# A change to a kernel

A Trainium2 kernel in Tile. Each change is traced through the code before it is run; then its result is given, and at the end why.

## The inputs

From the reference program:

~~~python
D_MODEL = 1024
BATCH = 1
SEQ = 256
DEPTH = 1
GRID_W = 64
CTX_LEN = 256
NA_HEADS = 8
NA_HEAD_DIM = 64
NA_WIDTH = NA_HEADS * NA_HEAD_DIM
NA_KH = 8
NA_KW = 16
DN_HEADS = 8
DN_DK = 64
DN_DV = 64
DN_QK_W = DN_HEADS * DN_DK
DN_WIDTH = DN_HEADS * DN_DV
DN_CONV_W = 2 * DN_QK_W + DN_WIDTH
DN_CHUNK = 64
CONV_K = 3
ROPE_BASE = 10000.0
EPS = 1e-6
PROJ_WIDTH = 4 * NA_WIDTH + DN_CONV_W + DN_WIDTH + 4 * DN_HEADS + 2 * D_MODEL
DEPTH_2 = 2
CHUNK = 64
SGU_GROUPS = 4
SGU_GROUP_DIM = 64
SGU_WIDTH = SGU_GROUPS * SGU_GROUP_DIM
SGU_BLOCK = 128
RET_HEADS = 4
RET_KDIM = 64
RET_VDIM = 64
POOL_WINDOWS = (2, 4, 8, 16)
POOL_GROUP_DIM = 64
POOL_WIDTH = 4 * POOL_GROUP_DIM
MLA_HEADS = 4
MLA_Q_RANK = 256
MLA_KV_RANK = 128
MLA_NOPE_DIM = 64
MLA_ROPE_DIM = 32
MLA_V_DIM = 64
Q_BLOCK = 128
N_BRANCH = 4
BRANCH_WIDTH = 256
D_FF = 2816
PLE_DIM = 256
ALPHA = (2 * DEPTH_2) ** 0.25
BETA = (8 * DEPTH_2) ** -0.25
LN_EPS = 1e-5
RMS_EPS = 1e-6
GN_EPS = 1e-5
IN_COLS = sum(IN_SIZES)
def setup_inputs(seed=0):
    out = dict(first_inputs(seed))
    for name, value in second_inputs(seed + 1).items():
        if name != "x":
            out[name + "_2"] = value
    return out
def setup_inputs(seed=0):
    import zlib
    import numpy as np
    out = dict(_drawn_inputs(seed))
    spreads = {}
    factors = {'ctx': 4.095,
     'mod_b': 8.0,
     'norm_w': 8.0,
     'na_q_norm': 8.0,
     'na_k_norm': 8.0,
     'na_rpb': 8.0,
     'dn_A_log': 2.939,
     'dn_norm_w': 8.0,
     'sgu_ln_g_2': 8.0,
     'sgu_ln_b_2': 8.0,
     'sgu_b_2': 3.332,
     'pool_scale_2': 5.162,
     'mla_q_norm_2': 8.0,
     'mla_kv_norm_2': 8.0}
    for name, (base, spread) in spreads.items():
        noise = np.random.default_rng([zlib.crc32(name.encode()), seed]).standard_normal(out[name].shape)
        drawn = base * np.exp(spread * noise) if base else spread * noise
        out[name] = jnp.asarray(drawn.astype(out[name].dtype))
    for name, factor in factors.items():
        out[name] = (out[name] * factor).astype(out[name].dtype)
    return out
~~~

## The kernel

This version passes the check below. Parts that the changes do not touch are left out, as marked.

~~~python
from contextlib import ExitStack
import concourse.bass as bass
import concourse.tile as tile
from concourse import mybir
FP32 = mybir.dt.float32
F32R = mybir.dt.float32r
I32 = mybir.dt.int32
ACT = mybir.ActivationFunctionType
ALU = mybir.AluOpType
AX = mybir.AxisListType
PSUM = bass.MemoryType.PSUM
D = 1024
T = 256
F = 2816
NF = F // 128
ALPHA = 4.0 ** 0.25
# ... lines 17 to 56 left out
COLS = {}
# ... lines 58 to 67 left out
NCOLS = _cols()
# ... lines 69 to 73 left out
class Kernel:
    def __init__(self, tc, ins, out, upto=None):
        self.tc, self.nc, self.i, self.out, self.upto = tc, tc.nc, ins, out, upto
        self.st = ExitStack()
        self.count, self.low = 0, "v"
        self.hold = []
    def pool(self, name, bufs=1, stack=None, **kw):
        return (stack or self.st).enter_context(self.tc.tile_pool(name=name, bufs=bufs, **kw))
    def load(self, key, part=0, parts=1, get=None):
        n = BW // parts
        raw = get()[:, 0:n] if get else self.raw_p.tile([128, n], FP32, tag="raw", name="raw")
        self.nc.sync.dma_start(out=raw, in_=self.i["W"][INDEX[key], :, part * n:(part + 1) * n])
        return raw
    def parts(self, raw, n, room=None):
# ... lines 88 to 90 left out
            h = self.h_p.tile([128, n], F32R, tag="wh", name="wh")
# ... lines 92 to 101 left out
    def block(self, key, part=0, parts=1, room=None):
        return self.parts(self.load(key, part, parts), BW // parts, room)
    def blockv(self, key, pat, **kw):
        h, lo = self.block(key)
        return h.rearrange(pat, **kw), lo.rearrange(pat, **kw)
    def halves(self, key, k, get=None):
        raw = get() if get else None
# ... lines 109 to 113 left out
    def mm3(self, out, a, b, first, last):
        mm = self.nc.tensor.matmul
        mm(out=out, lhsT=a[0], rhs=b[0], start=first, stop=False)
        mm(out=out, lhsT=a[0], rhs=b[1], start=False, stop=False)
        mm(out=out, lhsT=a[1], rhs=b[0], start=False, stop=last)
    def split(self, h, lo, src):
        self.nc.scalar.copy(out=h, in_=src)
        self.nc.vector.tensor_tensor(out=lo, in0=src, in1=h, op=ALU.subtract)
    def col(self, name, n=0):
        o, _ = COLS[name]
        return self.cols[:, o + n:o + n + 1]
    def cols_of(self, name):
        o, w = COLS[name]
        return self.cols[:, o:o + w]
    def bank(self, n=512):
        return self.st_p.tile([128, n], FP32, tag="st", name="ps")
    def pow_(self, out, x, mul, add):
        nc = self.nc
        nc.vector.tensor_scalar(out=out, in0=x, scalar1=mul, scalar2=add, op0=ALU.mult, op1=ALU.add)
        shape = list(out.shape)
        e = self.mhalf[0:shape[0], 0:1]
        if len(shape) == 3:
            e = e.unsqueeze(2)
        nc.gpsimd.tensor_tensor(out=out, in0=out, in1=e.to_broadcast(shape), op=ALU.pow)
    def run(self):
        nc = self.nc
# ... lines 140 to 156 stand in the diff
    def first(self, st):
        nc, I = self.nc, self.i
        acc_p, na_p = self.pool("acc1", 2, st, space=PSUM), self.pool("na1", 2, st, space=PSUM)
        self.raw_p, self.h_p, self.l_p = (self.pool(n, b, st) for n, b in (("raw1", 3), ("wh1", 4), ("wl1", 4)))
        one = self.pool("one1", 1, st)
        early_st = ExitStack()
        early = self.pool("early", 1, early_st, side="right")
        def tag(name, n, bufs, pool=one):
            def get(dt=FP32):
                return pool.tile([128, n], dt, tag=name, bufs=bufs, name=name)
# ... lines 167 to 173 stand in the diff
            return a
        def acc():
            return acc_p.tile([128, 512], FP32, tag="acc", name="acc")
        def nab(n=512):
            return na_p.tile([128, n], FP32, tag="na", name="nab")
        cT = one.tile([128, 8, 2], FP32, name="cT")
        nc.sync.dma_start(out=cT, in_=I["cT"])
        self.load_constants()
        rows = A16().rearrange("p (s d) -> p s d", s=4)
        sc = one.tile([128, 8, 2], FP32, name="sc")
        nc.scalar.activation(out=sc, in_=cT, func=ACT.Tanh, scale=0.5)
        nc.vector.scalar_tensor_tensor(out=sc, in0=sc, scalar=1.0, in1=cT, op0=ALU.add, op1=ALU.mult)
        nc.vector.tensor_scalar(out=sc, in0=sc, scalar1=0.5, scalar2=None, op0=ALU.mult)
        cs = one.tile([128, 8, 4], F32R, name="cs")
        nc.vector.tensor_copy(out=cs[:, :, 0:2], in_=sc)
# ... lines 189 to 196 stand in the diff
                    w = raw()
                    for k in range(2):
                        kk = 2 * kb + k
                        nc.tensor.matmul(out=ps[0:2, :], lhsT=sc[:, kk, :], rhs=w[:, k * 512:k * 512 + 512], start=(kk == 0), stop=(kk == 7))
# ... lines 201 to 207 left out
        def over_rms(n):
            ss = small(1, "ss")
            nc.scalar.activation(out=Q8()[:, 0:1024], in_=rows[:, n, :], func=ACT.Square, accum_out=ss)
# ... lines 211 to 213 left out
        modc = one.tile([128, 2, 8, 2], FP32, name="modc")
        def room():
            for get in (L4, QT4, L4, P4, L4, N4, L4, L4, KT8, NV8, X8, Q8):
# ... lines 217 to 226 left out
        for c in range(4):
# ... lines 228 to 231 left out
            for _ in mod_part(c, ps, lambda: next(blocks)):
                pass
            r = T2()[0:4, :]
            nc.scalar.copy(out=r, in_=ps[0:4, :])
            ps = self.bank()
            for q in range(4):
                nc.tensor.matmul(out=ps[:, 2 * q:2 * q + 2], lhsT=r[:, q * 128:(q + 1) * 128], rhs=sel4, start=True, stop=True)
            dst = modc[:, c // 2, (c % 2) * 4:(c % 2) * 4 + 4, :]
            nc.vector.tensor_tensor(out=dst, in0=ps[:, 0:8].rearrange("p (q s) -> p q s", s=2),
                                    in1=self.cols_of("mod_b")[:, c * 4:c * 4 + 4].unsqueeze(2).to_broadcast([128, 4, 2]), op=ALU.add)
        nc.sync.dma_start(out=rows[:, 2:4, :], in_=I["ctx"].rearrange("(t p) d -> p t d", p=128))
        nc.vector.scalar_tensor_tensor(out=modc[:, 1], in0=modc[:, 1], scalar=1.0,
                                       in1=self.cols_of("norm_w").unsqueeze(2).to_broadcast([128, 8, 2]), op0=ALU.add, op1=ALU.mult)
        o, w = C1["maskf"][0], C1["freq"][0] - C1["rope"][0]
        c1 = one.tile([128, 256 + w], FP32, name="c1")
        nc.sync.dma_start(out=c1[:, 0:256], in_=I["c1"][:, 128:384])
        nc.sync.dma_start(out=c1[:, 256:], in_=I["c1"][:, C1["rope"][0]:C1["freq"][0]])
        cc = {"trif": c1[:, 0:128], "trib": c1[:, 128:256]}
# ... lines 250 to 256 stand in the diff
        nc.sync.dma_start(out=mk[:, 0:256], in_=I["c1"][:, o:o + 256])
        for n in range(2):
# ... lines 259 to 271 stand in the diff
            xh, xl = xT[s]
            for g in range(2):
                for t in range(2):
                    ps = self.bank().rearrange("p (k t) -> p k t", k=4)
                    for k in range(4):
                        nc.tensor.transpose(ps[:, k, :], rows[:, 2 * s + t, (g * 4 + k) * 128:(g * 4 + k + 1) * 128], self.ident)
# ... lines 278 to 285 left out
                    sl = (slice(None), slice(g * 4, g * 4 + 4), slice(t * 128, t * 128 + 128))
                    nc.vector.tensor_copy(out=xh[sl], in_=v)
                    nc.vector.tensor_tensor(out=xl[sl], in0=v, in1=xh[sl], op=ALU.subtract)
        modulated(0, T2)
        def form_a(ps, key, ns=1):
# ... lines 291 to 293 left out
            for s in range(ns):
                for k, w in hv:
                    self.mm3(ps[:, s, :], w, (xT[s][0][:, k, :], xT[s][1][:, k, :]), k == 0, k == 7)
# ... lines 297 to 384 left out
        def l2rows(ps, mul, add, dst, rope_t):
# ... lines 386 to 392 left out
            s2 = rope[:, rope_t, 1].rearrange("p (g a b) -> p g a b", g=2, a=2)
# ... lines 394 to 414 left out
        ps = acc().rearrange("p (s t) -> p s t", s=2)
# ... lines 416 to 419 left out
        nc.scalar.copy(out=baT[0:32], in_=ps[0:32])
        ps = self.bank()
# ... lines 422 to 430 left out
        z, u, s1, s2, q1 = scratch(5)
# ... lines 432 to 453 left out
        ps = self.bank()
# ... lines 455 to 479 left out
        ps = self.bank()
# ... lines 481 to 698 left out
        st = [[step(d, n) for d in range(2)] for n in range(4)]
# ... lines 700 to 712 left out
        def od_part(d, t, get):
            po, tl = self.bank(), slice(t * 128, (t + 1) * 128)
# ... lines 715 to 728 left out
        for t in range(2):
# ... lines 730 to 734 left out
            nc.vector.tensor_tensor(out=hs(o), in0=hs(o), in1=ss.unsqueeze(2).to_broadcast([128, 8, 64]), op=ALU.mult)
# ... lines 736 to 738 left out
        weights2 = [self.pool(n, b, side="right") for n, b in (("raw2", 3), ("wh2", 4), ("wl2", 4))]
        yacc = X8().rearrange("p (m t) -> p m t", m=8)
        def gates(name, dst, m):
            ps = acc().rearrange("p (e t) -> p e t", e=2)
# ... lines 743 to 745 left out
        def branch(name, mb, u):
            ps = acc().rearrange("p (e t) -> p e t", e=2)
            hv = list(self.halves((name, mb), 4))
            for mm in range(2):
                sl = slice(mm * 128, (mm + 1) * 128)
                for k, w in hv:
                    self.mm3(ps[:, mm, :], (w[0][:, sl], w[1][:, sl]), (u[0][:, k, :], u[1][:, k, :]), k == 0, k == 3)
            return ps
        zd = QT4().rearrange("p (m t) -> p m t", m=4)
        def z_dn():
# ... lines 756 to 773 stand in the diff
        una = NV8(F32R).rearrange("p (a j t) -> p a j t", a=2, j=4)
        una = (una[:, 0], una[:, 1])
        zn = N4().rearrange("p (m t) -> p m t", m=4)
        for m in range(0, 4, 2):
            zm = zn[:, m:m + 2, :]
            z_tiles("z_na", m, zm)
            sl = slice(m, m + 2)
            nc.vector.tensor_tensor(out=zm, in0=zm, in1=oT[:, sl, :], op=ALU.mult)
            self.split(una[0][:, sl, :], una[1][:, sl, :], zm)
        self.low = "vp"
        g0 = mod_gate(0)
        for m in range(0, 8, 2):
            gates("g_na", yacc[:, m:m + 2, :], m)
            next(g0)
        next(g0)
        g1 = mod_gate(1)
        for mb in range(4):
            ps = branch("o_na", mb, una)
            sl = slice(2 * mb, 2 * mb + 2)
            nc.vector.scalar_tensor_tensor(out=yacc[:, sl, :], in0=yacc[:, sl, :], scalar=1.0, in1=ps, op0=ALU.add, op1=ALU.mult)
            next(g1)
        next(g1)
# ... lines 796 to 802 left out
        udn = Q8(F32R).rearrange("p (a j t) -> p a j t", a=2, j=4)
        udn = (udn[:, 0], udn[:, 1])
        self.split(udn[0], udn[1], odT)
        yb = B16(F32R).rearrange("p (a m t) -> p a m t", a=2, m=8)
        yh, yl = yb[:, 0], yb[:, 1]
        for mb in range(4):
            ps = branch("o_dn", mb, udn)
            sl = slice(2 * mb, 2 * mb + 2)
            a = T2().rearrange("p (e t) -> p e t", e=2)
            nc.vector.scalar_tensor_tensor(out=a, in0=gd[:, sl, :], scalar=1.0, in1=ps, op0=ALU.add, op1=ALU.mult)
# ... lines 813 to 836 stand in the diff
        self.rest = rest = self.pool("rest", 1, st)
        def tag(name, n, bufs):
            pool = two if name in ("XH", "XL", "T2", "U2", "YB") else rest
# ... lines 840 to 846 stand in the diff
        self.sgu = two.tile([128, 128], FP32, name="sgu")
# ... lines 848 to 863 stand in the diff
            acc = self.ffn(2, i, xt)
            if i == 0:
                plr = self.ple(1)
                next(plr)
            xt = self.norm(acc, 0.5, xa, i, 2, last=(i == 1))
            if i == 0:
                plr = next(plr)
    def acc1(self):
# ... lines 872 to 879 stand in the diff
        nc.sync.dma_start(out=pos, in_=self.i["pos"])
        fr = two.tile([128, 48], FP32, name="fr")
        o, w = C1["freq"]
        nc.sync.dma_start(out=fr, in_=self.i["c1"][:, o:o + w])
        pf = two.tile([128, 2], FP32, name="pf")
        nc.vector.tensor_copy(out=pf, in_=pos)
        self.rt = rt = two.tile([128, 304], FP32, name="rt")[:, 0:288].rearrange("p (c t f) -> p c t f", c=3, t=2)
        a, k, m = (self.T2()[:, 0:96].rearrange("p (t f) -> p t f", t=2) for _ in range(3))
        for t in range(2):
            nc.vector.tensor_scalar(out=a[:, t, :], in0=fr, scalar1=pf[:, t:t + 1], scalar2=None, op0=ALU.mult)
        rnd = 12582912.0
        nc.vector.tensor_scalar(out=k, in0=a, scalar1=0.15915494309189535, scalar2=None, op0=ALU.mult)
        nc.vector.tensor_scalar(out=k, in0=k, scalar1=rnd, scalar2=None, op0=ALU.add)
        nc.vector.tensor_scalar(out=k, in0=k, scalar1=-rnd, scalar2=None, op0=ALU.add)
        for c in (6.28125, 0.0019350051879882812, 3.0199159819e-07):
            nc.vector.scalar_tensor_tensor(out=a, in0=k, scalar=-c, in1=a, op0=ALU.mult, op1=ALU.add)
        nc.vector.tensor_scalar(out=a, in0=a, scalar1=3.1415925, scalar2=-3.1415925, op0=ALU.min, op1=ALU.max)
        nc.scalar.activation(out=rt[:, 1], in_=a, func=ACT.Sin)
        nc.vector.tensor_scalar(out=m, in0=a, scalar1=1.5707963, scalar2=-6.2831855, op0=ALU.is_gt, op1=ALU.mult)
        nc.vector.scalar_tensor_tensor(out=a, in0=a, scalar=1.5707964, in1=m, op0=ALU.add, op1=ALU.add)
        nc.vector.tensor_scalar(out=a, in0=a, scalar1=3.1415925, scalar2=-3.1415925, op0=ALU.min, op1=ALU.max)
        nc.scalar.activation(out=rt[:, 0], in_=a, func=ACT.Sin)
        nc.vector.tensor_scalar(out=rt[:, 2], in0=rt[:, 1], scalar1=-1.0, scalar2=None, op0=ALU.mult)
    def rope(self, dst, src, tmp, t, off, half):
        nc = self.nc
        n = src.shape[1]
        tab = lambda c: self.rt[:, c, t, off:off + half].unsqueeze(1)
        nc.vector.tensor_tensor(out=dst, in0=src, in1=tab(0).unsqueeze(1).to_broadcast([128, n, 2, half]), op=ALU.mult)
# ... lines 908 to 931 stand in the diff
            bn = self.small(12, "bn").rearrange("p (c s) -> p c s", c=2)
            for c in range(2):
                s = slice(c * 512, (c + 1) * 512)
                nc.vector.scalar_tensor_tensor(out=r[:, s], in0=acc[t, c], scalar=scale, in1=xa[:, t, s], op0=ALU.mult, op1=ALU.add)
# ... lines 936 to 940 left out
            if last:
                for c in range(2):
                    s = slice(c * 512, (c + 1) * 512)
# ... lines 944 to 947 left out
            for c in range(2):
                s = slice(c * 512, (c + 1) * 512)
                nc.vector.tensor_scalar(out=r[:, s], in0=r[:, s], scalar1=mv[:, 0:1], scalar2=rs, op0=ALU.subtract, op1=ALU.mult)
            for g in range(2):
                ps = self.bank().rearrange("p (k t) -> p k t", k=4)
                for k in range(4):
                    nc.tensor.transpose(ps[:, k, :], r[:, (g * 4 + k) * 128:(g * 4 + k + 1) * 128], self.ident)
                v = self.T2().rearrange("p (k t) -> p k t", k=4)
# ... lines 956 to 964 left out
        for t, r in enumerate(rs_):
            nc.gpsimd.tensor_tensor(out=xa[:, t, :], in0=r, in1=gb[:, 0, :], op=ALU.mult)
            nc.gpsimd.tensor_tensor(out=xa[:, t, :], in0=xa[:, t, :], in1=gb[:, 1, :], op=ALU.add)
            nc.gpsimd.tensor_scalar(out=xa[:, t, :], in0=xa[:, t, :], scalar1=ALPHA, scalar2=None, op0=ALU.mult)
        if j == 2 and not last:
            self.hold = [getattr(ins, "ins", ins), None]
        return xh, xl
    def up(self, ps, key, xt):
        w = self.blockv(key, "p (k c) -> p k c", k=8)
        for k in range(8):
            self.mm3(ps, (w[0][:, k, :], w[1][:, k, :]), (xt[0][:, k, :], xt[1][:, k, :]), k == 0, k == 7)
    def down(self, acc, w, a, first, last, ts=(0, 1), cs=(0, 1)):
        for t in ts:
            for c in cs:
                s, q = slice(c * 512, (c + 1) * 512), slice(t * 128, (t + 1) * 128)
                self.mm3(acc[t, c], (a[0][:, q], a[1][:, q]), (w[0][:, s], w[1][:, s]), first, last)
    def spare(self):
        for _ in range(2):
# ... lines 983 to 986 left out
    def down_tail(self, acc, kept, n, first):
        kept = kept[n:] + kept[:n]
        for cs in ((0,), (1,)):
            for m, (w, a) in enumerate(kept):
# ... lines 991 to 997 stand in the diff
        def down(f):
            if f < NF - TAIL:
                self.down(acc, self.block(("down", j, i, f)), todo[f], f == 0, False)
                return
            w = self.block(("down", j, i, f), room=next(spare, None))
            self.down(acc, w, todo[f], False, f == NF - 1, (0,))
            kept.append((w, todo[f]))
        for f in range(NF):
            ps = self.bank().rearrange("p (a t) -> p a t", a=2)
            for a in range(2):
                self.up(ps[:, a, :], ("up", j, i, f, a), xt)
                if f == 0 and a == 1:
                    self.low = "v"
            s = self.T2().rearrange("p (a t) -> p a t", a=2)
            nc.scalar.activation(out=s[:, 0, :], in_=ps[:, 0, :], func=ACT.Silu)
            nc.vector.tensor_tensor(out=s[:, 1, :], in0=s[:, 0, :], in1=ps[:, 1, :], op=ALU.mult)
            if f < NF - 6:
                g = self.H2(F32R)
            else:
                if f % 2 == 0:
                    more.append(self.YB(F32R))
                g = more[-1][:, f % 2 * 512:f % 2 * 512 + 512]
            g = g.rearrange("p (a t) -> p a t", a=2)
            self.split(g[:, 0, :], g[:, 1, :], s[:, 1, :])
# ... lines 1022 to 1027 stand in the diff
        return acc
    def ple(self, i):
        nc = self.nc
        p = self.U2().rearrange("p (k t) -> p k t", k=2)
        nc.sync.dma_start(out=p, in_=self.i["pT"][i])
        ph = self.M6(F32R)[:, 0:1024].rearrange("p (a k t) -> p a k t", a=2, k=2)
        self.split(ph[:, 0], ph[:, 1], p)
        acc = self.rows_acc()
        for k in range(2):
            self.down(acc, self.block(("ple", i, k)), (ph[:, 0, k, :], ph[:, 1, k, :]), k == 0, k == 1)
        yield
        out = self.PL8().rearrange("p (t d) -> p t d", t=2)
        for t in range(2):
# ... lines 1041 to 1046 stand in the diff
        for k0 in (0, 4):
            w = [self.block(("pg", i, k)) for k in range(k0, k0 + 4)]
            for t in range(2):
                for k in range(k0, k0 + 4):
                    self.down(acc, w[k - k0], (xt[0][:, k, :], xt[1][:, k, :]), k == 0, k == 7, (t,))
        for t in range(2):
            for c in range(2):
                s = slice(c * 512, (c + 1) * 512)
                th = self.T2()
                nc.scalar.activation(out=th, in_=acc[t, c], func=ACT.Tanh, scale=0.5)
                nc.vector.scalar_tensor_tensor(out=th, in0=th, scalar=1.0, in1=plr[:, t, s], op0=ALU.add, op1=ALU.mult)
                nc.vector.scalar_tensor_tensor(out=xa[:, t, s], in0=th, scalar=0.5, in1=xa[:, t, s], op0=ALU.mult, op1=ALU.add)
    def to_T(self, src, n, t, dst, width=128):
        nc = self.nc
        ps = self.bank().rearrange("p (j t) -> p j t", j=4)
        for j in range(n):
            nc.tensor.transpose(ps[0:width, j, :], src[:, j * width:(j + 1) * width], self.ident)
        nc.scalar.copy(out=dst[0:width, :, t * 128:(t + 1) * 128], in_=ps[0:width, 0:n, :])
    def token_mix(self, i, xt, xa):
        nc, I = self.nc, self.i
        def rows(g, width=512, batch=1):
            ps = [self.acc1() for _ in range(2)]
            for k0 in range(0, 4, batch):
                ws = [self.blockv(("win", i, g, k0 + n), "p (k n) -> p k n", k=2) for n in range(batch)]
# ... lines 1071 to 1084 left out
        def put(n, src):
            y = self.YB(F32R).rearrange("p (a k t) -> p a k t", a=2, k=2)
            self.split(y[:, 0], y[:, 1], src)
            ys[n] = (y[:, 0], y[:, 1])
        def latent(ps):
# ... lines 1090 to 1156 left out
            pT = [self.M4().rearrange("p (h q) -> p h q", h=4), self.H2().rearrange("p (h q) -> p h q", h=4)]
            parts = []
            for t, hh in ((0, (0, 1, 2, 3)), (1, (0, 1)), (1, (2, 3))):
# ... lines 1160 to 1168 left out
                p = self.T2().rearrange("p (h k) -> p h k", h=n)
# ... lines 1170 to 1172 left out
                nc.vector.tensor_tensor(out=p, in0=p, in1=sm.unsqueeze(2).to_broadcast([128, n, nk]), op=ALU.mult)
                parts.append((t, hh[0], n, p))
            yield
            for t, h0, n, p in parts:
                pp = self.bank().rearrange("p (c h q) -> p c h q", h=n, q=128)
                for c in range(t + 1):
                    for a in range(n):
                        nc.tensor.transpose(pp[:, c, a, :], p[:, a, c * 128:(c + 1) * 128], self.ident)
                nc.scalar.copy(out=pT[0][:, h0:h0 + n, t * 128:(t + 1) * 128], in_=pp[:, 0])
                if t:
                    nc.scalar.copy(out=pT[1][:, h0:h0 + n, :], in_=pp[:, 1])
            yield
            po = self.bank().rearrange("p (j t) -> p j t", j=2)
            for h in range(4):
                o = po[64 * (h % 2):64 * (h % 2) + 64, h // 2, :]
                sl = slice(h * 64, h * 64 + 64)
                nc.tensor.matmul(out=o, lhsT=mv[:, 0, sl], rhs=pT[0][:, h, :], start=True, stop=False)
                nc.tensor.matmul(out=o[:, 128:256], lhsT=mv[:, 1, sl], rhs=pT[1][:, h, :], start=False, stop=True)
            put(3, po)
# ... lines 1192 to 1198 stand in the diff
                self.rope(v4(part(a, t, 512)), v4(ps[t]), v4(part(a, 2 + t, 512)), t, 0, 32)
            sT = self.M6().rearrange("p (h i) -> p h i", h=4)
            o, w = C2["ret"]
            nc.sync.dma_start(out=sT, in_=I["c2"][:, o:o + w].rearrange("p (h i) -> p h i", h=4))
            ps = yield
            rv, sg = (self.H2().rearrange("p (t c) -> p t c", t=2) for _ in range(2))
            for t in range(2):
                self.to_T(part(a, t, 512), 4, t, qkT)
            for t in range(2):
                nc.scalar.copy(out=rv[:, t, :], in_=ps[t][:, 0:256])
# ... lines 1209 to 1211 left out
            for h in range(4):
                sl, j = slice(64 * (h % 2), 64 * (h % 2) + 64), h // 2
                s = self.bank()
                nc.tensor.matmul(out=s[:, 0:256], lhsT=qkT[sl, 2 + j, 0:128], rhs=qkT[sl, j, :], start=True, stop=True)
# ... lines 1216 to 1222 stand in the diff
                for h in range(4):
                    sl = slice(h * 64, h * 64 + 64)
                    if t == 0:
# ... lines 1226 to 1231 left out
                bc = lambda a: a.unsqueeze(2).to_broadcast([128, 4, 64])
# ... lines 1233 to 1243 left out
            for t, d in enumerate(ds):
                for j in range(2):
                    nc.tensor.transpose(yT[:, j, t * 128:(t + 1) * 128], d[:, 2 * j:2 * j + 2, :].rearrange("p h c -> p (h c)"), self.ident)
            put(1, yT)
            yield
        def gating_pooling(ps):
            vl, pz = (self.H2().rearrange("p (t c) -> p t c", t=2) for _ in range(2))
            r1, r2 = self.R4(), self.R4()
            lg = r1[:, 0:512].rearrange("p (a c) -> p a c", a=2)
            for a in range(2):
                nc.sync.dma_start(out=lg[:, a, :], in_=I["sgu_gb"][i, a].partition_broadcast(128))
            sw = r2[:, 0:512].rearrange("p (g t) -> p g t", g=4)
            nc.sync.dma_start(out=sw, in_=I["sgu_w"][i])
            nc.gpsimd.tensor_tensor(out=sw, in0=sw, in1=self.sgu.unsqueeze(1).to_broadcast([128, 4, 128]), op=ALU.mult)
            sb = r2[0:1, 512:1024]
            nc.sync.dma_start(out=sb, in_=I["sgu_b"][i])
# ... lines 1260 to 1262 left out
            nc.sync.dma_start(out=mat, in_=I["c2"][:, o:o + w].rearrange("p (g t) -> p g t", g=4))
            wp = gb[:, 1536:1664].rearrange("p (j d) -> p j d", j=2)
            nc.sync.dma_start(out=wp, in_=I["pool_w"][i])
            for t in range(2):
                nc.scalar.copy(out=pz[:, t, :], in_=ps[t][:, 256:512])
# ... lines 1268 to 1270 left out
                nc.vector.bn_stats(out=bn, in_=v)
                nc.vector.bn_aggr(out=mv2, in_=bn)
                self.pow_(rs, mv2[:, 1:2], 1.0, 4e-5)
                nc.vector.tensor_scalar(out=v, in0=v, scalar1=mv2[:, 0:1], scalar2=rs, op0=ALU.subtract, op1=ALU.mult)
# ... lines 1275 to 1281 stand in the diff
                o = pp[64 * (g % 2):64 * (g % 2) + 64, g // 2, :]
                sl = slice(g * 64, g * 64 + 64)
                nc.tensor.matmul(out=o, lhsT=pz[:, 0, sl], rhs=mat[:, g, 0:256], start=True, stop=False)
                nc.tensor.matmul(out=o[:, 128:256], lhsT=pz[:, 1, sl], rhs=mat[:, g, 256:384], start=False, stop=True)
            pl = part(0)
            nc.scalar.copy(out=pl, in_=pp)
            uT = self.H2().rearrange("p (j t) -> p j t", j=2)
            pu = self.acc1().rearrange("p (j t) -> p j t", j=2)
            for j in range(2):
                self.up(pu[:, j, :], ("sgu_u", i, j), xt)
            double_gelu(uT, pu, part(1))
            yield
            pp = [self.bank(512) for _ in range(2)]
            y = part(2)
            for g in range(4):
                sl, j = slice(64 * (g % 2), 64 * (g % 2) + 64), g // 2
                o = pp[j][sl, 0:256]
                nc.tensor.matmul(out=o, lhsT=wp[sl, j, :], rhs=pl[sl, j, :], start=True, stop=True)
            for j in range(2):
                nc.scalar.activation(out=y[:, j, :], in_=pp[j][:, 0:256], func=ACT.Identity, scale=self.cols_of(("ps", i))[:, j:j + 1])
            put(2, y)
# ... lines 1303 to 1315 left out
        def branch(n):
# ... lines 1317 to 1328 left out
            for c in range(2):
                w = self.blockv(("br", i, n, c), "p (k n) -> p k n", k=2)
                for m2 in range(2):
                    m = 4 * c + 2 * m2
                    ps = self.acc1().rearrange("p (a t) -> p a t", a=2)
                    for a in range(2):
                        sl = slice((2 * m2 + a) * 128, (2 * m2 + a + 1) * 128)
                        for k in range(2):
                            self.mm3(ps[:, a, :], (w[0][:, k, sl], w[1][:, k, sl]), (ys[n][0][:, k, :], ys[n][1][:, k, :]), k == 0, k == 1)
# ... lines 1338 to 1342 left out
        def go(*gens):
            for g in gens:
                next(g)
# ... lines 1346 to 1353 left out
        pool = gating_pooling(rows(3))
        go(pool, lat, ret, pool, br[0], lat, ret, br[0], pool, lat, ret, br[0], pool, br[0])
        for n in range(4):
# ... lines 1357 to 1363 stand in the diff
        kept, spare = [], self.spare()
        for k in range(8):
            a, w = (mt[0][:, k, :], mt[1][:, k, :]), self.block(("wo", i, k), room=next(spare, None))
            self.down(acc, w, a, k == 0, k == 7, (0,))
            kept.append((w, a))
        self.down_tail(acc, kept, 5, True)
        return acc
def _consts():
# ... lines 1372 to 1375 left out
    def put(c, table, name, a):
        o, w = table[name]
        c[:, o:o + w] = np.asarray(a).reshape(128, w)
    put(c1, C1, "ident", np.eye(128))
    put(c1, C1, "trif", p[:, None] <= p[None, :])
    put(c1, C1, "trib", p[:, None] >= p[None, :])
    put(c1, C1, "maskf", np.where(p[None, :] >= p[:, None], 0.0, -BIG))
    put(c1, C1, "maskb", np.where(p[None, :] <= p[:, None], 0.0, -BIG))
# ... lines 1384 to 1417 left out
def layout(inp):
# ... lines 1419 to 1421 left out
    w_in = inp["w_in"][0]
# ... lines 1423 to 1427 left out
    def put(key, a):
        a = a.reshape(128, -1)
        W[INDEX[key], :, :a.shape[1]] = a
    def kpc(a, k):
        return a.reshape(k, 128, -1).transpose(1, 0, 2)
    for c in range(6):
        for k in range(4):
            put(("mod", c, k), kpc(inp["mod_w"][0][k * 256:(k + 1) * 256, c * 512:(c + 1) * 512], 2))
    for name in ("dn", "z_dn", "z_na", "g_na", "g_dn"):
        for m in range(sizes[name] // 128):
            put((name, m), kpc(w_in[:, off[name] + m * 128:off[name] + (m + 1) * 128], 8))
    put(("ba",), kpc(w_in[:, off["b"]:off["b"] + 32], 8))
    for name in ("na_k", "na_v", "na_q"):
        for k in range(4):
            put((name, k), kpc(w_in[k * 256:(k + 1) * 256, off[name]:off[name] + 512], 2))
# ... lines 1443 to 1450 stand in the diff
    def pc(name, a):
        o, w = COLS[name]
        cols[:, o:o + w] = np.asarray(a).reshape(128, w)
    pc("norm_w", col(inp["norm_w"][0], 8))
    pc("mod_b", col(inp["mod_b"][0], 24))
    pc("conv", inp["conv_w"][0].reshape(3, 12, 128).transpose(2, 1, 0))
    pc("qn", np.tile(inp["na_q_norm"][0], 2))
    pc("kn", np.tile(inp["na_k_norm"][0], 2))
    pc("dnn", np.tile(inp["dn_norm_w"][0], 2))
    for i in range(2):
        for j in (1, 2, 3):
            pc((f"g{j}", i), col(inp[f"ln{j}_g_2"][i], 8))
            pc((f"b{j}", i), col(inp[f"ln{j}_b_2"][i], 8))
        pc(("ps", i), col(inp["pool_scale_2"][i], 2))
        pc(("mq", i), col(inp["mla_q_norm_2"][i], 2))
        pc(("mkv", i), col(inp["mla_kv_norm_2"][i], 1))
        for j in (1, 2):
            wu, wd = inp[f"ffn{j}_up_2"][i], inp[f"ffn{j}_down_2"][i]
            for f in range(NF):
                for a in range(2):
                    o = a * F + f * 128
                    put(("up", j, i, f, a), kpc(wu[:, o:o + 128], 8))
                put(("down", j, i, f), wd[f * 128:(f + 1) * 128])
        w2 = inp["w_in_2"][i]
        at = lambda lo, hi: w2[:, lo:hi]
        groups = (at(1792, 2208), at(512, 1024), at(1024, 1536), np.concatenate([at(256, 512), at(1536, 1792)], 1))
        for g, w in enumerate(groups):
            w = np.pad(w, ((0, 0), (0, 512 - w.shape[1])))
            for k in range(4):
                put(("win", i, g, k), kpc(w[k * 256:(k + 1) * 256], 2))
        for m in range(2):
            put(("sgu_u", i, m), kpc(at(m * 128, (m + 1) * 128), 8))
        put(("uq", i), kpc(inp["mla_w_uq_2"][i], 2))
        put(("ukv", i), inp["mla_w_ukv_2"][i])
        for n in range(4):
            for m in range(8):
                o = 2208 + n * 1024 + m * 128
                put(("gate", i, n, m), kpc(at(o, o + 128), 8))
            for c in range(2):
                put(("br", i, n, c), kpc(inp["w_branch_2"][i, n][:, c * 512:(c + 1) * 512], 2))
        for k in range(8):
            put(("wo", i, k), inp["w_out_2"][i][k * 128:(k + 1) * 128])
            put(("pg", i, k), inp["w_ple_gate_2"][i][k * 128:(k + 1) * 128])
        for k in range(2):
            put(("ple", i, k), inp["w_ple_2"][i][k * 128:(k + 1) * 128])
    ck = np.arange(64)
    dx = np.clip(ck[None, :] - ck[:, None], -15, 15) + 15
    out = {
        "W": W,
        "cols": cols,
        "x": inp["x"][0],
        "ctx": inp["ctx"][0],
        "cT": np.stack([col(inp["c"][0], 8), col(inp["c_ctx"], 8)], -1),
# ... lines 1504 to 1510 stand in the diff
    out["pT"] = inp["p_2"][:, 0].reshape(2, 256, 2, 128).transpose(0, 3, 2, 1)
    out["sgu_gb"] = np.stack([inp["sgu_ln_g_2"], inp["sgu_ln_b_2"]], 1)
    out["sgu_w"] = inp["sgu_w_2"].transpose(0, 3, 1, 2)
    out["sgu_b"] = inp["sgu_b_2"].reshape(2, 1, 512)
    out["pool_w"] = inp["pool_w_2"].reshape(2, 2, 2, 64, 64).transpose(0, 2, 3, 1, 4).reshape(2, 128, 2, 64)
    out["c1"], out["c2"] = _consts()
    return {k: np.ascontiguousarray(v) for k, v in out.items()}
def kernel(**inputs):
# ... lines 1519 to 1524 left out
    out = nc.dram_tensor("out", (T, D), FP32, kind="ExternalOutput").ap()
# ... lines 1526 to 1528 left out
    return r.results[0]["out"].reshape(1, T, D)
~~~

## The check

Each version is built for the chip and then run in the instruction-level simulator with its race detector on. The run must end, and the outputs must be finite and agree with the reference within bounds. A version can fail by a data race, a semaphore race, a deadlock, NaN or inf, wrong values, a read of memory that it has not written, or a refusal by the build. The simulator fills memory that was never written with NaN and refuses most reads of bytes that still belong to an earlier tile. Tile gives a tile its slot at its first write; tiles of one tag take their slots in the order in which the code first writes them, while other ready work may be reordered; a deadlock over slots is found when the kernel is built. The race detector takes semaphore waits and drains, with what follows from them, as order. Queue order serves between TensorE's matmuls and transposes, except in the row-tile case below; on another engine it does not order a compute instruction's write after an earlier compute instruction's read, whatever the distance. It also counts as data races, when nothing orders them, two engines on one PSUM bank and 32-partition quadrant, reads included; two matmuls from different row tiles of one tiling mode into one bank and quadrant; and two Pool instructions in which different Q7 cores both read or both write the same 16 partitions, the cores being counted from each operand's start partition. A wait on an engine's compute instruction covers its earlier compute instructions. Most reads of SBUF or PSUM bytes last written under another tensor's name are refused, padding included.

## Change 1, to the kernel above

~~~diff
--- before.py
+++ after.py
@@ -140,17 +140,20 @@
         with self.st:
             one = self.one = self.pool("one")
             self.st_p = self.pool("st", 4, space=PSUM)
-            self.cols = one.tile([128, 192], FP32, name="cols")[:, 0:NCOLS]
+            self.cols = one.tile([128, 208], FP32, name="cols")[:, 0:NCOLS]
             self.ident = one.tile([128, 128], FP32, name="ident")
-            self.mhalf = self.pool("edge", side="right").tile([128, 24], FP32, name="mhalf")[:, 0:1]
+            self.identR = one.tile([128, 128], F32R, name="identR")
+            def tag(name):
+                return lambda dt=FP32: one.tile([128, 2048], dt, tag=name, bufs=1, name=name)
+            self.XHa, self.XLa, self.X8 = (tag(n) for n in ("XHa", "XLa", "X8"))
+            self.xt0 = self.new_xt(0)
+            self.mhalf = one.tile([128, 16], FP32, name="mhalf")[:, 0:1]
+            self.ones = self.pool("edge", side="right").tile([128, 24], FP32, name="ones")[:, 0:1]
             nc.vector.memset(self.mhalf, -0.5)
             with ExitStack() as s1:
-                x1 = self.first(s1)
-                if self.upto == "first":
-                    nc.sync.dma_start(out=self.out.rearrange("(t p) d -> p t d", p=128), in_=x1)
-                    return
+                xt = self.first(s1)
             with ExitStack() as s2:
-                self.second(s2, x1)
+                self.second(s2, xt)
     def load_constants(self):
         self.nc.scalar.dma_start(out=self.ident, in_=self.i["c1"][:, 0:128])
         self.nc.scalar.dma_start(out=self.cols, in_=self.i["cols"])
@@ -167,7 +170,7 @@
             return get
         A16, B16, Q8, NV8, L4 = tag("A16", 4096, 1, early), tag("B16", 4096, 1), tag("Q8", 2048, 2), tag("NV8", 2048, 1), tag("L4", 1024, 5)
         Y2, QT4, KT8, N4, QR2 = tag("Y2", 512, 4), tag("QT4", 1024, 1), tag("KT8", 2048, 1, early), tag("N4", 1024, 1), tag("QR2", 512, 2, early)
-        P4, PR, MR, S1, X8 = tag("P4", 1024, 1, early), tag("PR", 256, 2, early), tag("MR", 512, 1), tag("S1", 512, 2, early), tag("X8", 2048, 1, self.one)
+        P4, PR, MR, S1, X8 = tag("P4", 1024, 1, early), tag("PR", 256, 2, early), tag("MR", 512, 1), tag("S1", 512, 2, early), self.X8
         T2, U2, F2 = tag("T2", 512, 3), tag("U2", 512, 2), tag("F2", 512, 2)
         def small(n, name, shape=None):
             a = one.tile([128, n], FP32, tag="sm" + name, bufs=2, name=name)
@@ -189,8 +192,6 @@
         nc.vector.tensor_tensor(out=cs[:, :, 2:4], in0=sc, in1=cs[:, :, 0:2], op=ALU.subtract)
         sel4 = one.tile([4, 2], FP32, name="sel4")
         nc.vector.tensor_tensor(out=sel4, in0=self.ident[0:4, 0:2], in1=self.ident[0:4, 2:4], op=ALU.add)
-        sel3 = one.tile([4, 1], FP32, name="sel3")
-        nc.vector.tensor_tensor(out=sel3, in0=sel4[:, 0:1], in1=self.ident[0:4, 1:2], op=ALU.add)
         def mod_part(c, ps, raw=None):
             for kb in range(4):
                 if c == 3 and kb % 2:
@@ -250,7 +251,7 @@
         for n in ("rope", "namask"):
             a = 256 + C1[n][0] - C1["rope"][0]
             cc[n] = c1[:, a:a + C1[n][1]]
-        identR = one.tile([128, 128], F32R, name="identR")
+        identR = self.identR
         nc.vector.tensor_copy(out=identR, in_=self.ident)
         maskR = []
         mk = T2()
@@ -259,13 +260,13 @@
             m = one.tile([128, 128], F32R, name=f"mask{n}")
             nc.vector.tensor_copy(out=m, in_=mk[:, n * 128:n * 128 + 128])
             maskR.append(m)
-        ones = one.tile([128, 16], FP32, name="ones")[:, 0:1]
+        ones = self.ones
         nc.vector.memset(ones, 1.0)
-        ab = one.tile([128, 32], FP32, name="ab")
+        ab = one.tile([128, 48], FP32, name="ab")[:, 0:32]
         nc.sync.dma_start(out=ab[:, 0:16], in_=I["dt_bias"].partition_broadcast(128))
         nc.sync.dma_start(out=ab[:, 16:32], in_=I["a_log"].partition_broadcast(128))
         xT = {}
-        xT[0] = tuple(one.tile([128, 8, 256], F32R, name=n) for n in ("xh", "xl"))
+        xT[0] = self.xt0
         xc = B16(F32R).rearrange("p (a k t) -> p a k t", a=2, k=8)
         xT[1] = (xc[:, 0], xc[:, 1])
         def modulated(s, get):
@@ -756,18 +757,18 @@
             for m in range(0, 4, 2):
                 z_tiles("z_dn", m, zd[:, m:m + 2, :])
         self.low = "p"
-        gate = None
+        gcol = one.tile([128, 8], FP32, name="gcol")
         def mod_gate(c):
-            nonlocal gate
             ps = nab()
             yield from mod_part(4 + c, ps)
             r = MR()[0:4, :]
             nc.scalar.copy(out=r, in_=ps[0:4, :])
-            nc.sync.dma_start(out=r[1:2, :], in_=I["mod_bg"][:, c * 512:(c + 1) * 512])
             ps = nab()
-            nc.tensor.matmul(out=ps, lhsT=sel3.to_broadcast([4, 128]), rhs=r, start=True, stop=True)
-            gate = gate if c else N4()
-            nc.scalar.mul(out=gate[:, c * 512:(c + 1) * 512], in_=ps, mul=0.5)
+            for q in range(4):
+                nc.tensor.matmul(out=ps[:, 2 * q:2 * q + 2], lhsT=r[:, q * 128:(q + 1) * 128], rhs=sel4, start=True, stop=True)
+            g = gcol[:, c * 4:c * 4 + 4]
+            nc.vector.tensor_tensor(out=g, in0=ps[:, 0:8].rearrange("p (q s) -> p q s", s=2)[:, :, 0], in1=self.cols_of("mod_b")[:, 16 + c * 4:20 + c * 4], op=ALU.add)
+            nc.vector.tensor_scalar(out=g, in0=g, scalar1=0.5, scalar2=None, op0=ALU.mult)
             yield
         self.low = "p"
         z_dn()
@@ -813,24 +814,19 @@
             nc.vector.tensor_tensor(out=a, in0=a, in1=yacc[:, sl, :], op=ALU.add)
             self.split(yh[:, sl, :], yl[:, sl, :], a)
         self.raw_p, self.h_p, self.l_p = weights2
-        ps = [[acc() for _ in range(2)], [nab() for _ in range(2)]]
-        for c in range(2):
+        x0 = Q8().rearrange("p (k t) -> p k t", k=8)
+        nc.sync.dma_start(out=x0, in_=I["xT"])
+        xt = self.new_xt(0)
+        for m in range(8):
+            w = self.blockv(("out", m), "p (k c) -> p k c", k=8)
+            ps = (acc if m % 2 else nab)()[:, 0:256]
             for k in range(8):
-                w = self.block(("out", k), c, 2)
-                for t in range(2):
-                    tl = slice(t * 128, (t + 1) * 128)
-                    self.mm3(ps[t][c], (yh[:, k, tl], yl[:, k, tl]), w, k == 0, k == 7)
-        x1 = X8().rearrange("p (t d) -> p t d", t=2)
-        xs = [L4() for _ in range(2)]
-        for t in range(2):
-            nc.sync.dma_start(out=xs[t], in_=I["x"][t * 128:(t + 1) * 128, :])
-        for c in range(2):
-            s = slice(c * 512, (c + 1) * 512)
-            for t in range(2):
-                nc.vector.tensor_tensor(out=x1[:, t, s], in0=ps[t][c], in1=gate[:, s], op=ALU.mult)
-                nc.vector.tensor_tensor(out=x1[:, t, s], in0=x1[:, t, s], in1=xs[t][:, s], op=ALU.add)
-        return x1
-    def second(self, st, x1):
+                self.mm3(ps, (w[0][:, k, :], w[1][:, k, :]), (yh[:, k, :], yl[:, k, :]), k == 0, k == 7)
+            v = T2()[:, 0:256]
+            nc.vector.scalar_tensor_tensor(out=v, in0=ps, scalar=gcol[:, m:m + 1], in1=x0[:, m, :], op0=ALU.mult, op1=ALU.add)
+            self.split(xt[0][:, m, :], xt[1][:, m, :], v)
+        return xt
+    def second(self, st, xt):
         nc, I = self.nc, self.i
         self.acc_p = self.pool("acc2", 4, st, space=PSUM)
         self.two = two = self.pool("two", 1, st)
@@ -840,7 +836,7 @@
             def get(dt=FP32):
                 return pool.tile([128, n], dt, tag=name, bufs=bufs, name=name)
             return get
-        self.XH, self.XL, self.R4 = tag("XH", 2048, 2), tag("XL", 2048, 2), tag("R4", 1024, 2)
+        self.XH, self.XL, self.R4 = tag("XH", 2048, 1), tag("XL", 2048, 1), tag("R4", 1024, 2)
         self.H2, self.T2, self.U2 = tag("H2", 512, 7), tag("T2", 512, 4), tag("U2", 512, 2)
         self.GB, self.P8, self.PL8, self.G8 = tag("GB", 2048, 1), tag("P8", 2048, 1), tag("PL8", 2048, 1), tag("G8", 2048, 2)
         self.YB, self.M4, self.M6 = tag("YB", 1024, 3), tag("M4", 1024, 4), tag("M6", 1536, 1)
@@ -848,16 +844,22 @@
         nc.sync.dma_start(out=self.sgu, in_=I["c2"][:, 0:128])
         self.half = two.tile([1, 64], FP32, name="half")
         nc.vector.memset(self.half, 0.5)
-        self.rope_tables()
-        xt = self.transposed(x1)
+        xa = self.X8().rearrange("p (t d) -> p t d", t=2)
+        plr = None
+        def first_rows():
+            for t in range(2):
+                for c in range(2):
+                    ps = self.bank()
+                    for k in range(4):
+                        for a in range(2):
+                            nc.tensor.matmul(out=ps[:, k * 128:(k + 1) * 128], lhsT=xt[a][:, 4 * c + k, t * 128:(t + 1) * 128], rhs=self.identR, start=a == 0, stop=a == 1)
+                    nc.scalar.mul(out=xa[:, t, c * 512:(c + 1) * 512], in_=ps, mul=ALPHA)
+        def first_ple():
+            nonlocal plr
+            plr = self.ple_rows(0)
         self.low = "p"
-        plr = self.ple(0)
-        next(plr)
-        plr = next(plr)
-        xa = x1
-        nc.gpsimd.tensor_scalar(out=xa, in0=xa, scalar1=ALPHA, scalar2=None, op0=ALU.mult)
         for i in range(2):
-            xt = self.norm(self.ffn(1, i, xt), 0.5, xa, i, 0)
+            xt = self.norm(self.ffn(1, i, xt, {4: first_rows, 7: self.rope_tables, 10: first_ple} if i == 0 else {}), 0.5, xa, i, 0)
             acc = self.token_mix(i, xt, xa)
             xt = self.norm(acc, 0.5, xa, i, 1)
             self.ple_gate(i, xt, xa, plr)
@@ -872,8 +874,8 @@
         return self.acc_p.tile([128, 512], FP32, tag="acc", name="acc")
     def small(self, n, name):
         return self.two.tile([128, n], FP32, tag="sm" + name, bufs=3, name=name)
-    def new_xt(self):
-        return tuple(a(F32R).rearrange("p (k t) -> p k t", k=8) for a in (self.XH, self.XL))
+    def new_xt(self, n):
+        return tuple(a(F32R).rearrange("p (k t) -> p k t", k=8) for a in ((self.XH, self.XL) if n else (self.XHa, self.XLa)))
     def rope_tables(self):
         nc, two = self.nc, self.two
         pos = two.tile([128, 2], I32, name="pos")
@@ -908,24 +910,13 @@
         for a in range(2):
             nc.vector.tensor_tensor(out=tmp[:, :, a, :], in0=src[:, :, 1 - a, :], in1=tab(2 - a).to_broadcast([128, n, half]), op=ALU.mult)
         nc.vector.tensor_tensor(out=dst, in0=dst, in1=tmp, op=ALU.add)
-    def transposed(self, x):
-        nc = self.nc
-        xh, xl = self.new_xt()
-        for g in range(2):
-            for t in range(2):
-                ps = self.bank().rearrange("p (k t) -> p k t", k=4)
-                for k in range(4):
-                    nc.tensor.transpose(ps[:, k, :], x[:, t, (g * 4 + k) * 128:(g * 4 + k + 1) * 128], self.ident)
-                sl = (slice(None), slice(g * 4, g * 4 + 4), slice(t * 128, t * 128 + 128))
-                self.split(xh[sl], xl[sl], ps)
-        return xh, xl
     def norm(self, acc, scale, xa, i, j, last=False):
         nc = self.nc
         gb = self.GB().rearrange("p (a d) -> p a d", a=2)
         for a in range(2):
             nc.sync.dma_start(out=gb[:, a, :], in_=self.i["lngb"][i, j, a].partition_broadcast(128))
         gcol, bcol = self.cols_of((f"g{j + 1}", i)), self.cols_of((f"b{j + 1}", i))
-        xh, xl = (None, None) if last else self.new_xt()
+        xh, xl = (None, None) if last else self.new_xt(0 if j == 2 else 1)
         rs_ = []
         for t in range(2):
             r = self.R4()
@@ -991,7 +982,7 @@
                 self.down(acc, w, a, first and m == 0, m == len(kept) - 1, (1,), cs)
     def rows_acc(self):
         return {(t, c): self.acc1() for t in range(2) for c in range(2)}
-    def ffn(self, j, i, xt):
+    def ffn(self, j, i, xt, between={}):
         nc = self.nc
         acc = self.rows_acc()
         todo, kept, spare, more = [], [], self.spare(), []
@@ -1022,6 +1013,8 @@
             todo.append((g[:, 0, :], g[:, 1, :]))
             if f >= 2:
                 down(f - 2)
+            if f in between:
+                between[f]()
         down(NF - 2)
         down(NF - 1)
         self.down_tail(acc, kept, 5, False)
@@ -1041,6 +1034,21 @@
             for c in range(2):
                 nc.scalar.copy(out=out[:, t, c * 512:(c + 1) * 512], in_=acc[t, c])
         yield out
+    def ple_rows(self, i):
+        nc = self.nc
+        p = self.U2().rearrange("p (k t) -> p k t", k=2)
+        nc.sync.dma_start(out=p, in_=self.i["pT"][i])
+        ph = self.M6(F32R)[:, 0:1024].rearrange("p (a k t) -> p a k t", a=2, k=2)
+        self.split(ph[:, 0], ph[:, 1], p)
+        w = [self.block(("ple", i, k)) for k in range(2)]
+        out = self.PL8().rearrange("p (t d) -> p t d", t=2)
+        for t in range(2):
+            acc = {(t, c): self.bank() for c in range(2)}
+            for k in range(2):
+                self.down(acc, w[k], (ph[:, 0, k, :], ph[:, 1, k, :]), k == 0, k == 1, (t,))
+            for c in range(2):
+                nc.scalar.copy(out=out[:, t, c * 512:(c + 1) * 512], in_=acc[t, c])
+        return out
     def ple_gate(self, i, xt, xa, plr):
         nc = self.nc
         acc = self.rows_acc()
@@ -1192,7 +1200,7 @@
             yield
         def retention(ps):
             qkT = self.M4().rearrange("p (j t) -> p j t", j=4)
-            a = self.XH()
+            a = self.XHa()
             part = lambda x, n, w: x[:, n * w:(n + 1) * w]
             for t in range(2):
                 v4 = lambda a: a.rearrange("p (n h d) -> p n h d", n=8, h=2)
@@ -1216,7 +1224,7 @@
                 nc.tensor.matmul(out=s[:, 256:384], lhsT=qkT[sl, 2 + j, 128:256], rhs=qkT[sl, j, 128:256], start=True, stop=True)
                 nc.vector.tensor_tensor(out=sT[:, h, :], in0=s[:, 0:384], in1=sT[:, h, :], op=ALU.mult)
             yield
-            b = self.XL()
+            b = self.XLa()
             ds = []
             for t in range(2):
                 y = self.bank(256).rearrange("p (h c) -> p h c", h=4)
@@ -1275,7 +1283,7 @@
                 nc.gpsimd.tensor_tensor(out=v, in0=v, in1=lg[:, 0, :], op=ALU.mult)
                 nc.gpsimd.tensor_tensor(out=v, in0=v, in1=lg[:, 1, :], op=ALU.add)
             yield
-            e = self.XH()
+            e = self.XHa()
             part = lambda n: e[:, n * 512:(n + 1) * 512].rearrange("p (j t) -> p j t", j=2)
             pp = self.bank().rearrange("p (j t) -> p j t", j=2)
             for g in range(4):
@@ -1357,7 +1365,7 @@
             for _ in range(1 if n == 0 else 5):
                 go(br[n])
         mer = mers[0]
-        mt = self.new_xt()
+        mt = self.new_xt(0)
         for m in range(0, 8, 2):
             self.split(mt[0][:, m:m + 2, :], mt[1][:, m:m + 2, :], mer[:, m:m + 2, :])
         acc = self.rows_acc()
@@ -1443,8 +1451,8 @@
     for name in ("na", "dn"):
         for m in range(4):
             put(("o_" + name, m), kpc(inp["w_o_" + name][0][:, m * 256:(m + 1) * 256], 4))
-    for k in range(8):
-        put(("out", k), inp["w_out"][0][k * 128:(k + 1) * 128])
+    for m in range(8):
+        put(("out", m), kpc(inp["w_out"][0][:, m * 128:(m + 1) * 128], 8))
     def col(a, n):
         return np.asarray(a).reshape(n, 128).T
     cols = np.zeros((128, NCOLS), f)
@@ -1504,7 +1512,7 @@
         "dt_bias": inp["dn_dt_bias"][0].reshape(16),
         "a_log": inp["dn_A_log"][0].reshape(16),
         "rpb": inp["na_rpb"][0][:, 4:11][:, :, dx].transpose(2, 0, 1, 3),
-        "mod_bg": inp["mod_b"][:, 2048:],
+        "xT": inp["x"][0].T.reshape(8, 128, 256).transpose(1, 0, 2),
     }
     out["lngb"] = np.stack([np.stack([inp[f"ln{j}_g_2"], inp[f"ln{j}_b_2"]], 1) for j in (1, 2, 3)], 1)
     out["pos"] = inp["positions_2"].reshape(2, 128).T
~~~

### Trace

1. The hunks in order.
   - `run`: `cols` goes from 192 to 208 columns. `identR`, `mhalf` and the tags XHa, XLa, X8 (2048 columns, one slot each) go into pool `one`; `ones` goes to `edge`. `xt`, not `x1`, is handed over.
   - `first`: `X8 = self.X8`; `sel3` goes; `identR`, `ones` and `xT[0]` become aliases; `ab` is widened.
   - `mod_gate`: the gate becomes per-channel columns in `gcol` [128,8], instead of a row broadcast in N4.
   - Output projection: computed transposed, with `x0` in Q8 and `xt = new_xt(0)`.
   - `second`: XH and XL drop to one slot; callbacks run in `ffn` at f = 4, 7, 10.
   - `new_xt(n)`, `norm`, retention, pooling and `mt` choose between the two tag pairs; `ple_rows` is added.
   - Layout: `("out", m)` is recut, `xT` is added, `mod_bg` goes.

2. Gate algebra. `cs` columns are hi(c), hi(ctx), lo(c), lo(ctx), so rows 0 to 3 of `r` follow that order. `sel4` is `ident[0:4,0:2] + ident[0:4,2:4]`, hence its column 0 is e0+e2. For q=0 the matmul gives [128,2] from `r[:, 0:128]`, and q=3 fills columns 6:8. `[:, :, 0]` takes c, shape [128,4]. The bias is `mod_b` columns 16:20 for c=0 and 20:24 for c=1, channels 2048 to 3071, which is what `mod_bg` held. The 0.5 is kept. Four `start=True` matmuls share a bank: the Trainium skill's PSUM page says such a start clears bits, not data, and nothing accumulates afterwards, so the earlier columns stay.

3. Does any reader of the old gate remain? `gate`, `sel3` and `mod_bg` appear only in removed lines among those printed. `gcol` has columns 0:4 and 4:8 written by the two generators before the projection loop; both generators' last `next` is called earlier in the code.

4. Output projection. `put(("out", m), kpc(w_out[:, m*128:...], 8))` is [128, 8*128] = 1024 columns, and `blockv(..., k=8)` gives w[:, k, :] of [128,128]. The keys are m = 0..7, the same eight as before. `mm3(ps, w_k, y_k)` gives channels of block m by 256 tokens over k = 0..7. `ps` is 256 columns of one bank, alternating na (m even) and acc (m odd).
   `scalar_tensor_tensor` forms ps*gcol[:, m] + x0[:, m, :], with one PSUM input. `xT` is x.T cut to (8,128,256) and transposed to (128,8,256): partition p, block k is channel 128k+p, the same as `mod_b` by `col`. Values match.

5. Slots at that point. `x0 = Q8()` is the last Q8 tile; its two slots were held by tiles whose readers stand earlier in the code, `udn` among them. `xt = new_xt(0)` needs XHa and XLa, held by `self.xt0`, whose readers through `form_a` and the gates come before this loop. Is anything read from `xT[0]` after the first split? No printed line does so; the loop reads only `yh`, `yl`, `w`, `x0` and `gcol`. No cycle.

6. Pool lifetimes. `xt` is in `one`, which stays open after `s1` closes, so `second` reads live bytes. `identR` is written by `tensor_copy(out=identR, in_=self.ident)` in `first` and read in `second` under the same tile. `mhalf` is memset in `run`, `ones` in `first`.

7. `first_rows` at f=4. For t, c and k the stationary operand is `xt[a][:, 4c+k, 128 tokens]` and the moving one identR: out is tokens by channels, columns k*128. Within column group k, a=0 starts and a=1 adds. The next group's start clears bits only after group k is finished, so sums stand. The bank is an `st` one, while the open accumulations of `ffn` are in the four acc banks; no start reaches across. ScalarE writes `xa` = ALPHA*x, four blocks covering [128,2,1024]. The X8 slot was that of `yacc`, whose last reader is in `first`. `xa` is first read in `norm`, after the whole `ffn`.

8. Which `xt` does the closure see? The assignment `xt = self.norm(self.ffn(1, i, xt, ...))` happens after `ffn` returns, so at f=4 it is the original. `plr` is set by `nonlocal` at f=10, before `ple_gate`.

9. `rope_tables` at f=7 takes three T2 tiles of four. The `s` tile of f=7 is already consumed by `split`, and f=8's `s` has the fourth or a released slot. `self.rt` is read first in `token_mix`. No cycle.

10. `ple_rows` at f=10: two `wh`/`wl` pairs out of four are held, then four banks in pairs. All four acc tiles are occupied by `ffn`, so a bank taken from acc would have had to wait for `norm`'s reads; the code takes `self.bank()`. t=0 fills two banks and copies, t=1 two more; st has four slots and the f=10 `ps` is released by its Silu and multiply. `down(..., (t,))` uses keys (t,0) and (t,1), which exist. PL8 is written whole.

11. Single-slot XH/XL. Is a tile wanted while its own predecessor is still to be read? ffn1 reads pair a; norm j=0 writes XH/XL. Token mix reads XH/XL, while `a`, `e` and `mt` use XHa and `b`, `mt` use XLa. The second part of retention reads `a` by `to_T` after `ps = yield`; `e` is taken only at pooling's second `next`. The old version had two XH slots with one held by `xt`, which sgu_u and the gates still read, so `a` and `e` already shared the other; the order is the same. `mt` follows all readers of `e` and `b`. norm j=1 writes XH again after the branches have read `xt`; ffn2 reads it; norm j=2 writes pair a after `wo` read `mt`. i=1 repeats. The lines of `latent` and `spare` are left out; whether they take XH or XL cannot be seen.

12. Space. In `first`, two 8 KiB tiles and identR only move, and the changes are about 64 B each for `cols`, `mhalf`, `ab`, plus 32 B for `gcol`, against `ones` and `sel3`. In `second`, 16 KiB of XH/XL is exchanged for XHa/XLa, and growth is about 640 B (identR, `mhalf`, `cols`). The total cannot be formed.

13. Legality. No new Pool or DMA operand touches PSUM; F32R matmul operands are written as F32R by copy and subtract. The DMA of `xT` is FP32 to FP32.

14. Weighing: no fault followed. The riskiest access is the reuse of the single-slot XHa/XH tags; it is closed by `new_xt(0 if j == 2 else 1)` with every reader ahead of the next writer. Residual doubt lies in space and the left-out users of XH. The forecast is a pass.

Verdict before the run: it passes the check (chance of passing: 79 in 100).

### Result

The version passed the check.

## Why change 1 passed

A near version deadlocked:

~~~text
DeadlockException: Deadlock detected!
Tile GB_9733 (needed by I-9734, InstDMACopy from kernel.py::917) is waiting for a slot of tag 'GB' (without tag= or offset=, a tile's tag is its name) of pool 'rest' (bufs=1); all of that tag's slots are held by GB_8017.
Tile XH_8110 (needed by I-8120, InstTensorCopy from kernel.py::1295) is waiting for a slot of tag 'XH' (without tag= or offset=, a tile's tag is its name) of pool 'two' (bufs=1); all of that tag's slots are held by XH_7456.
[cut]
~~~

From that version to this one:

~~~diff
--- before.py
+++ after.py
@@ -1284,5 +1284,5 @@
                 nc.gpsimd.tensor_tensor(out=v, in0=v, in1=lg[:, 1, :], op=ALU.add)
             yield
-            e = self.XH()
+            e = self.XHa()
             part = lambda n: e[:, n * 512:(n + 1) * 512].rearrange("p (j t) -> p j t", j=2)
             pp = self.bank().rearrange("p (j t) -> p j t", j=2)
~~~

The easiest break is the pooling tile `e`. The change cuts `self.XH` to one slot, and `norm` for j = 0 fills it through `new_xt(0 if j == 2 else 1)`. That `xt` is still needed by `self.up(pu[:, j, :], ("sgu_u", i, j), xt)`, which stands after the first write of `e`, `nc.scalar.copy(out=pl, in_=pp)`. The line that keeps this right is `e = self.XHa()`: its slot's previous tile is retention's `a`, last read on the printed lines by `to_T`, ahead of `e`.

The near version differs only there, with `e = self.XH()`. Its message has XH_8110, needed by I-8120, waiting for the one slot of tag 'XH' held by XH_7456. The holder is likely the `xt` of `norm`; I-8120, at line 1295, is the copy into `pl` by the numbering of the hunk below the message. The holder cannot be released until its last reader has run, and `sgu_u` among its readers comes later in the code. Tile may run ready work early, so code order alone does not close the wait; the message shows that it did close, but which later reader was held back is not printed. The GB wait is likely a knock-on: GB_8017 is likely pooling's `gb`, whose `wp` matmuls follow.

The rule comes from the message and the check's text: a tile waits for a slot of its tag, in code order of first writes. Tile found it while building, so nothing reached a chip.

The trace in hindsight. Step 11 decided it: it paired each tile of XH, XL, XHa and XLa with its predecessor's readers, and noted that `sgu_u` still reads `xt` while `e` is in use, which is the very point where the near version deadlocks. Step 11 rested partly on left-out lines, those of `latent` and `spare`, and on the unseen lines that resume retention before pooling's second `next`; step 12 could form no space total. The pass settles in the build and the simulator that the slots and the space suffice; the chip was not run.

To carry over. When a tag is cut to one slot and its users are spread over two tags, check for each new tile that every read of the slot's previous tile stands before the new tile's first write in the code.
